# A change to a kernel

A Trainium2 kernel in raw Bass. Each change is traced through the code before it is run; then its result is given, and at the end why.

## The inputs

From the reference program:

~~~python
D_MODEL = 1024
BATCH = 1
SEQ = 256
DEPTH = 2
CTX_LEN = 256
GRID_W = 64
N_EVEN = (DEPTH + 1) // 2
N_ODD = DEPTH // 2
EPS = 1e-6
MLA_HEADS = 8
QK_NOPE = 64
QK_ROPE = 32
QK_HEAD = QK_NOPE + QK_ROPE
V_HEAD = 64
Q_LORA = 256
KV_LORA = 128
MLA_WIDTH = MLA_HEADS * V_HEAD
ROPE_BASE = 10000.0
ATTN_BLOCK = 128
S5_WIDTH = 512
S5_GROUP = 16
S5_GROUPS = S5_WIDTH // S5_GROUP
S5_STATE = 64
S5_MIN_STEP = 1e-3
S5_MAX_STEP = 1e-1
EVEN_IN = Q_LORA + KV_LORA + QK_ROPE + S5_WIDTH
EVEN_OUT = MLA_WIDTH + S5_WIDTH
HY_WIDTH = D_MODEL
FILT_EMB = 33
FILT_BANDS = (FILT_EMB - 1) // 2
FILT_HIDDEN = 64
SHORT_CONV = 3
HY_MIN_DECAY = -math.log(1e-2) / 1.5
HY_MAX_DECAY = -math.log(1e-2) / 0.3
N_EXPERTS = 64
TOP_K = 6
EXPERT_FF = 256
SHARED_FF = 256
ROUTE_SCALE = 2.5
MOE_BLOCK = 256
kernel_name = 'hybrid_mla_s5_hyena_moe_prefix_dit'
~~~

The reference program's inputs, by name, type and shape:

~~~text
x: float32 [1, 256, 1024]
c: float32 [1, 1024]
ctx: float32 [1, 256, 1024]
c_ctx: float32 [1024]
ada_w: float32 [2, 1024, 6144]
ada_b: float32 [2, 6144]
ev_w_in: float32 [1, 1024, 928]
mla_q_norm: float32 [1, 256]
mla_w_uq: float32 [1, 256, 768]
mla_kv_norm: float32 [1, 128]
mla_w_ukv: float32 [1, 128, 1024]
mla_q_qknorm: float32 [1, 96]
mla_k_qknorm: float32 [1, 96]
s5_lam_re: float32 [1, 2, 32, 64]
s5_lam_im: float32 [1, 2, 32, 64]
s5_log_step: float32 [1, 2, 32]
s5_b_re: float32 [1, 2, 32, 64, 16]
s5_b_im: float32 [1, 2, 32, 64, 16]
s5_c_re: float32 [1, 2, 32, 16, 64]
s5_c_im: float32 [1, 2, 32, 16, 64]
s5_d: float32 [1, 512]
s5_glu_w: float32 [1, 512, 512]
s5_glu_b: float32 [1, 512]
ev_w_out: float32 [1, 1024, 1024]
hy_w_in: float32 [1, 1024, 3072]
hy_conv_w: float32 [1, 3, 3072]
hy_conv_b: float32 [1, 3072]
hy_f_w1: float32 [1, 33, 64]
hy_f_b1: float32 [1, 64]
hy_f_w2: float32 [1, 64, 64]
hy_f_b2: float32 [1, 64]
hy_f_w3: float32 [1, 64, 2048]
hy_f_freq: float32 [1, 64]
hy_bias: float32 [1, 1024]
hy_w_out: float32 [1, 1024, 1024]
moe_router_w: float32 [2, 1024, 64]
moe_router_b: float32 [2, 64]
moe_w_gate: float32 [2, 64, 1024, 256]
moe_w_up: float32 [2, 64, 1024, 256]
moe_w_down: float32 [2, 64, 256, 1024]
moe_sh_gate: float32 [2, 1024, 256]
moe_sh_up: float32 [2, 1024, 256]
moe_sh_down: float32 [2, 256, 1024]
~~~

## The kernel

This version passes the check below. Parts that the changes do not touch are left out, as marked.

~~~python
import math
from contextlib import ExitStack
import numpy as np
import concourse.bass as bass
from concourse import mybir
F32 = mybir.dt.float32
U32 = mybir.dt.uint32
BF16 = mybir.dt.bfloat16
ALU = mybir.AluOpType
ACT = mybir.ActivationFunctionType
AX = mybir.AxisListType
P = 128
D = 1024
KD = D // P
# ... lines 15 to 28 left out
NE, TOPK, FF = 64, 6, 256
# ... lines 30 to 32 left out
RING, FIRST_SLOT, SHARED = 6, 3, 2
S, HALF = 64, 32
STATIC = 4
FIXED = STATIC + 1
PAIRS = STATIC // 2
NG = PAIRS + (NE - STATIC) // 3
BIG = STATIC + NG - PAIRS
TRIPLES = NG - PAIRS
LATE = 8
# ... lines 42 to 45 left out
SPLIT = 3
# ... lines 47 to 52 left out
WEXP = KD * FF * 2 + (FF // P) * D
# ... lines 54 to 74 left out
def columns_of(n):
    if n < PAIRS:
        return [(2 * n, slice(0, S)), (2 * n + 1, slice(S, 2 * S))]
    c = STATIC + 3 * (n - PAIRS)
# ... lines 79 to 81 left out
def group_of(c):
    return c // 2 if c < STATIC else PAIRS + (c - STATIC) // 3
class Chain:
    def __init__(self, eng, semaphore, sem):
        self.eng, self.own, self.sem, self.n, self.counts = eng, semaphore, sem, 0, {}
# ... lines 87 to 94 left out
def program(nc, A):
    with ExitStack() as ctx:
        sems = {}
        def sem(name):
            if name not in sems:
                sems[name] = ctx.enter_context(nc.semaphore(name))
            return sems[name]
# ... lines 102 to 184 left out
        sql = (at(rk + 1536, 512), at(rl + 128, 512))
        sqh = tiles(rl + 640, 3, 512, QKH)
        est = at(r_h, 4096).rearrange("p (s r t) -> p s r t", r=2, t=NT5)
        ys = at(r_h, 1024).rearrange("p (t g c) -> p t g c", t=T5, c=C5)
        stb = at(ri, XCH * NT5).rearrange("p (s r g) -> p s r g", r=2, g=GP)
        yT = at(rl, 1024).rearrange("p (i t c) -> p i t c", i=4, t=T5)
        zT = tiles(ra + 4096, 4, L)
        def s5(name):
            a, w = S5P[name]
            v = at(rh + a, w)
            return v if w == NT5 else v.rearrange("p (t c) -> p t c", c=C5)
        def sm(i, n=1):
            return at(ri + NT5 * i, NT5 * n)
        pw = at(ri + NT5 * 30, 18 * NT5).rearrange("p (r j t) -> p r j t", r=2, j=9)
        fb = at(ri + NT5 * 48, 2 * NT5 * C5).rearrange("p (r t c) -> p r t c", r=2, c=C5)
        tmp5 = ri + NT5 * 81
        bt_tmp = at(rj, 4 * TW).rearrange("p (g j c) -> p g j c", g=4, c=C5)
        rs0 = at(rj, 512)
        td = at(rj, GP * C5, 2 * C5).rearrange("p (i q c) -> p i q c", q=4, c=C5)
        td4 = at(rj + GP * C5, 4 * C5).rearrange("p (i c) -> p i c", c=C5)
        m1 = r_free
        m2 = m1 + RING * WEXP
        wring = at(m1, RING * WEXP).rearrange("p (b n) -> p b n", b=RING)
        rows_of, picked = tiles(m2, 2, D), at(m2 + 2 * D, D)
        xgT = tiles(r_h + KD * L, KD, P)
        m3 = m2 + 3 * D
        yb = at(m3, 3 * D // 2).bitcast(BF16).rearrange("p (s n) -> p s n", s=3)
        yr = at(r_row, D)
        sgs, hTs = at(m3, 2 * L), tiles(r_cst + CST["cos"][0], 2, L)
        assert CST["sin"][0] == CST["cos"][0] + L
        m4 = m3 + 3 * D // 2
        oh = at(m4, L).bitcast(BF16).rearrange("p (b t) -> p b t", b=2)
        sg, hh = at(m4 + L, FF), at(m4 + L + FF, FF)
        hT2 = tiles(m4 + L + 2 * FF, 2, P)
        r_mc = m4 + L + 2 * FF + 2 * P
        ov_oh = at(m2 + D, L, S)
        r_sel = r_mc + NMCST
        r_keep = r_h + KD * L + KD * P
        selg = at(r_keep, 2 * SG * S).bitcast(BF16).rearrange("p (t g s) -> p t g s", t=2, g=SG)
        sel = at(r_sel, 4 * S).rearrange("p (b t s) -> p b t s", b=2, t=2)
        r_tab = r_sel + 4 * S
        pos = tiles(r_tab, 2, NE)
        rt = at(r_tab + 2 * NE, 4 * NE).rearrange("p (t e c) -> p t e c", t=2, c=2)
        wtab = at(r_tab + 6 * NE, NG)
        tokf = at(r_tab + 6 * NE + NG, NG)
        flags = at(r_flag, 2, 1).bitcast(U32)
        ib = at(r_tab + 8 * NE, 1, S).bitcast(U32)
        ov = at(r_tab + 8 * NE + 8, 16, S)
        order = at(r_tab + 8 * NE + 24, NE, 1).bitcast(U32)
        iota_last = at(r_tab + 9 * NE + 24, S)
        hot = [tiles(a, 2, P) for a in (r_sel, r_tab + 10 * NE + 24)]
        assert r_tab + 10 * NE + 24 + 2 * P <= rz
        def rt_at(i, n):
            base, first = (r_row, 0) if i < 16 else (r_keep + 8 * NE, 16) if i < 24 else (m2 + 2 * D, 24)
            return at(base + NE * (i - first), n)
        rw = rt_at(24, KD * NE).rearrange("p (k t) -> p k t", k=KD)
        lt = rt_at(32, L)
        folded = rt_at(36, NE)
        NR = 4
        unsorted = rt_at(24, 2 * P).rearrange("p (k t) -> p k t", k=2)
        unsorted_t = rt_at(28, 2 * P).rearrange("p (k t) -> p k t", k=2)
        sorting = rt_at(32, P)
        loads, ahead = rt_at(34, NE), rt_at(35, NE)
        rank_at = rt_at(37, NE)
        own, rank, count, extent, crowded = (rt_at(0, NE)[:, i:i + 1] for i in range(5))
        oh_last = at(r_sel, L)
        rparts = rt_at(16, NE * NR).bitcast(BF16).rearrange("p (t e c) -> p t e c", t=2, c=NR)
        def mcst(name, i=0, n=None):
            a, w = MCST[name]
            return at(r_mc + a + i, w if n is None else n)
        def gate_up(slot, k):
            return wring[:, slot, k * 2 * FF:(k + 1) * 2 * FF]
        def w_down(slot, f, c):
            a = 2 * KD * FF + f * D + c * 512
            return wring[:, slot, a:a + 512]
        def down_aside(c):
            return c % RING == SHARED + RING - FIRST_SLOT and c < 2 * RING
        def w_down_of(c, f, half):
            a = r_h + f * D + half * 512
            return at(a, 512) if down_aside(c) else w_down(slot_of(c), f, half)
# ... lines 265 to 275 stand in the diff
            return li * loads(TRIPLES - 1) + loads(t)
        def triple_loads(t, li):
            def loads(last):
                return sum(2 if split_gate_up(c) else 1 for i in range(t % 2, last + 1, 2)
                           for c in range(STATIC + 3 * i, STATIC + 3 * i + 3) if c >= FIXED)
            return li * loads(TRIPLES - 1) + loads(t)
        TABLES = 1 + NSETS
        def table_of(n, groups=1):
            a = L + 3 * NR * (n % SG)
            return ps[:, HT, a:a + 3 * NR * groups]
        def acc(k):
            return ps[:, ACC + k // 2, (k % 2) * L:(k % 2 + 1) * L]
        def most_tokens(li, eng):
            return eng.value_load(flags[:, li:li + 1], min_val=0, max_val=L + HALF)
        def overflow(eng, body, most, s=1):
            with eng.If(most > s * S):
                with eng.Fori(0, NE) as i:
                    body(s, i)
                if s < L // S:
                    overflow(eng, body, most, s + 1)
            eng.nop()
        h2 = m1 + 2 * WEXP
        h3 = m1 + 3 * WEXP
        hyw = at(m1 + WEXP, 3 * 4096).rearrange("p (b k n) -> p b k n", b=3, k=KD)
        hyo = tiles(m1, KD, D)
        zt = tiles(m1 + 8192, KD, L)
        x0 = tiles(m1 + 10240, KD, L)
        xvs = tiles(h3, 2 * KD, L)
        pp = at(h3 + 4096, 2 * 4 * L).rearrange("p (b i t) -> p b i t", b=2, i=4)
        zs = tiles(h3 + 6144, 2, HYW)
        hf = tiles(h3 + 8192, 4, HYW)
        HR, HS = tiles(h3 + 12288, 2, HYW), tiles(h3 + 14336, 2, HYW)
        YR, YS = tiles(m2, 2, HYW), tiles(m2 + 2048, 2, HYW)
        zd = YS
        hsq = tiles(h3 + 12288, 4, HYW)
        ytmp, ZR, ZS = (tiles(h3 + 8192 + 1024 * i, 2, HYW // 2) for i in (0, 1, 3))
        f_w3 = at(m1 + 2048, 2048, FH)
        f_w1 = at(m1 + 4096, FH, FE)
        f_w2 = at(m1 + 4096 + FH, FH, FH)
        hid = tiles(m1 + 4096 + 2 * FH, 2, L, FH)
        hsc = m1 + 4096 + 2 * FH + 2 * L
        hns = at(m2 + 5120, 8)
        HC = {"fc": h3 + 16384, "fs": h3 + 16640, "zemb": h3 + 17408, "ic": m2 + 4096, "is": m2 + 4608, "decay": m1}
        assert h3 + 17408 + L <= m2 and hsc + 4 * L <= m1 + WEXP and m2 + 5128 <= r_mc
        def hcst(name, k=2, rows=P):
            v = at(HC[name], HCST[name][1], rows)
            return v if k == 1 else v.rearrange("p (k t) -> p k t", k=k)
        HYP = (2, 4, 3, 5, 0, 1)
        odd_part = [at(h3 + 16896, 512), at(h3 + 17664, 512)]
        def by_parity(name):
            return tiles(HC[name], 2, P)
        def row_bank(t, j):
            return (4, 5, 6, (1, 3)[t])[j]
        ada_sums = [at(h3 + 6144 + ADC * k, ADC) for k in range(4)]
        row_pick = at(h3 + 18176, 4 * GROUP - 2)
        def short(c):
            return x0[:, c] if c < KD else xvs[:, c - KD]
        def scol(li, j, k, m=0):
            return mod[:, li, j, k, m:m + 1]
        score_bank = (0, 1, 5)
        KEY_SUM = tuple(range(9, 17))
        def ada_chunk(pe, i):
            c, first, last_one = (i - FIRST, FIRST, LATER - 1) if i < LATER else (i - LATER, LATER + 1, NADC - 1)
            if i == LATER + 1:
                pe.wait_ge(sem("modc_ready"), 1)
            elif i == NADC - 1:
                pe.wait_ge(sem("ada_mm"), NADC - 1)
                for k in range(4):
                    a = 2 * (GROUP - 1 - 2 * k)
                    pe.matmul(ps[32 * k:32 * k + 2 * GROUP, 7, :], row_pick[:, a:a + 2 * GROUP], ada_sums[k], start=False, stop=False, skip_group_check=True)
            for half in range(2):
                pe.wait_ge(sem(f"ada_in{half}"), 16 * (i - FIRST + 1))
                for k in range(4):
                    a = 2 * (GROUP - 1 - c)
                    last = pe.matmul(ps[32 * k:32 * k + 2 * GROUP, 7, :], scz[:, 4 * half + k, a:a + 2 * GROUP], ada_half(i, half)[:, k],
                                     start=i == first and half == 0, stop=i == last_one and half == 1, skip_group_check=True)
                last.then_inc(sem("ada_used" if half == 0 else "ada_mm"), 1)
        def ada_turn(pe, n):
            pe.wait_ge(sem("adrow_ready"), 2 + n)
            for j in range(4):
# ... lines 356 to 366 left out
            h, t = n // 2, n % 2
            act.wait_ge(sem("pT_mm"), n + 1)
            if h >= 2:
                act.wait_ge(sem("pv_mm"), h // 2)
            ch.then(f(pT[:, h % 2, :, t * P:(t + 1) * P], ps[:, 2 + n % 2, :].rearrange("p (k q) -> p k q", k=4), ACT.Copy), "pT_ready")
        def attend_out(dve, ch, p):
            dve.wait_ge(sem("pv_mm"), p + 1)
            ch.then(dve.tensor_copy(att[:, p], ps[:, 4, 0:L]), "att_ready")
        def est_done(b):
            return (13, 14, 19, 20, 21, 22, 23, 24)[b]
        def head_tile(h, of_keys):
            return (h % 4, h // 4) if of_keys else (h // 2, h % 2)
        block = ctx.enter_context(nc.Block())
        @block.sync
        def _(sp):
            def load(dst, src, name, n=16):
                sp.dma_start(dst, src).then_inc(sem(name), 16)
            def ada_load(i):
                if i == FIRST:
                    sp.wait_ge(sem("ada_mm"), 1)
                elif i == SECOND:
                    sp.wait_ge(sem("kk_mm"), 2)
                for half in range(2):
                    if i > FIRST:
                        sp.wait_ge(sem("ada_used" if half == 0 else "ada_mm"), i - FIRST if half == 0 else i)
                    load(ada_half(i, half), A["ada_w"][i][:, 4 * half:4 * half + 4], f"ada_in{half}")
            load(at(r_cols, NCOLS), A["cols"], "small_in")
            load(at(r_cst, NCST), A["cst"], "small_in")
            load(xT, A["xT"], "x_in")
            load(at(rh, NS5P), A["s5p"], "s5p_in")
            load(cx, A["ctxT"], "ctx_in")
            for i in range(FIRST):
                load(ada_first[i], A["ada_w"][i], f"ada_c{i}")
            load(w_in[:, :, 0:UOFF], A["w_in"][:, :, 0:UOFF], "win_in")
            load(w_in[:, :, UOFF:], A["w_in"][:, :, UOFF:], "uw_in")
            load(w_uq, A["w_uq"], "uw_in")
            load(w_ukv, A["w_ukv"], "uw_in")
            for i in range(FIRST, SECOND):
                ada_load(i)
            sp.wait_ge(sem("u_evicted"), 4)
            load(scr["u_scr"].rearrange("(i p) t c -> p i (t c)", p=P), u_sb.rearrange("p i t c -> p i (t c)"), "uscr_out")
            sp.wait_ge(sem("uscr_out"), 16)
            for t in range(T5):
                load(U[t * C5:(t + 1) * C5], scr["u_scr"][:, t].rearrange("(g p) c -> p g c", p=C5), "U_in")
            ada_load(SECOND)
            sp.wait_ge(sem("s5_tables"), 6)
            for q in range(4):
                load(scr["k_scr"].rearrange("r (i q) n -> r i q n", q=4)[:, :, q], kk[32 * q:32 * q + 32].rearrange("p i j c -> p i (j c)"), "kscr_out")
            for i in range(SECOND + 1, FILL_AT):
                ada_load(i)
            sp.wait_ge(sem("kscr_out"), 64)
            sp.wait_ge(sem("bt_turned"), 16)
            for t in range(T5):
                for g2 in range(2):
                    load(toep[t * C5:(t + 1) * C5].rearrange("p (g b) m -> p g b m", b=2)[:, :, g2],
                         scr["k_scr"][g2 * C5:(g2 + 1) * C5, :, (T5 - 1 - t) * C5:(2 * T5 - 1 - t) * C5], "toep_in")
                if t == 3:
                    ada_load(FILL_AT)
            for i in range(FILL_AT + 1, LATER - 1):
                ada_load(i)
            load(w_att[0], A["ev_w_out"][:, 0:1], "wout_in")
            load(w_att[1], A["ev_w_out"][:, 1:4], "wout_in")
            ada_load(LATER - 1)
            sp.wait_ge(sem("pv_mm"), HEADS // 2)
            sp.wait_ge(sem("wout_in"), 32)
            load(glu_w, A["glu_w"], "wout_in")
            load(w_s5, A["ev_w_out"][:, 4:], "wout_in")
            def first_experts(li, experts):
                for e in experts:
                    load(wring[:, slot_of(e)], A["w_experts"][li, e], f"w_pair{min(e // 2, 1)}")
            def moe_loads(li):
                sp.wait_ge(sem("x_mixed"), KD * (li + 1))
                load(rw, A["router_w"][li], "rw_in")
                load(rt_at(0, NE), A["router_b"][li:li + 1].broadcast_to([P, NE]), "rw_in")
                load(at(r_mc, NMCST), A["mcst"], "rw_in")
                first_experts(li, (3, 4))
                def expert_at(c):
                    return sp.value_load(order[0:1, c:c + 1], min_val=0, max_val=NE - 1)
                GUW = 2 * KD * FF
                FRONT = GUW // 2
# ... lines 447 to 453 stand in the diff
                        part = slice(0, FRONT) if front else slice(FRONT, GUW)
                        load(wring[:, slot_of(c), part], A["w_experts"][li, experts[c]][:, part], f"w_gu{t % 2}")
                def half_loads(columns, experts, t, down):
                    part, name = (slice(GUW, WEXP), f"w_dn{t % 2}") if down else (slice(0, GUW), f"w_gu{t % 2}")
                    for c in columns:
                        if c - RING >= 0:
                            sp.wait_ge(sem("dn_mm" if down else "gu_mm"), li * (DOWNS if down else NG) + group_of(c - RING) + 1)
                        else:
                            sp.wait_ge(sem("sh_gu"), 2 * (li + 1))
                        if down and down_aside(c - RING) and not down_aside(c):
                            sp.wait_ge(sem("sh_down"), li + 1)
                        load(at(r_h, 2 * D) if down and down_aside(c) else wring[:, slot_of(c), part], A["w_experts"][li, experts[c]][:, part], name)
                sp.wait_ge(sem("tables_ready"), TABLES * li + 1)
                first = {c: expert_at(c) for c in range(FIXED, STATIC + 6)}
                half_loads((5,), first, 0, False)
                half_loads((5,), first, 0, True)
                for front in (True, False):
                    gate_up_part((6,), first, 0, front)
                    gate_up_part((7,), first, 1, front)
                half_loads((6,), first, 0, True)
                half_loads((7,), first, 1, True)
                gate_up_part((8, 9), first, 1, True)
                gate_up_part((8, 9), first, 1, False)
                half_loads((8, 9), first, 1, True)
# ... lines 478 to 484 stand in the diff
                        continue
                    if whole(t):
                        for c in triple:
                            sp.wait_ge(sem("dn_mm"), li * DOWNS + group_of(c - RING) + 1)
                            load(wring[:, slot_of(c)], A["w_experts"][li, experts[c]], f"w_gu{t % 2}")
                        continue
                    half_loads(triple, experts, t, False)
                    half_loads(triple, experts, t, True)
                if li == 0:
                    sp.wait_ge(sem("hscr_out"), 16)
                    sp.wait_ge(sem("dn_mm"), NG - 1)
                    for n in range(3):
                        load(hyw[:, n], A["hy_w_in"][HYP[n]], f"hyw_in{n}")
                sp.wait_ge(sem("dn_mm"), (li + 1) * DOWNS)
                sp.wait_ge(sem("hscr_out"), 16 * (li + 1))
                def more(s, i):
                    sp.wait_ge(sem(f"ov_d{li}"), i * OVD + OVD * NE * (s - 1) + 1)
                    e = sp.value_load(order[0:1, bass.ds(i, 1)], min_val=0, max_val=NE - 1)
                    sp.dma_start(wring[:, 0], A["w_experts"][li, e]).then_inc(sem(f"ov_w{li}"), 16)
                overflow(sp, more, most_tokens(li, sp))
            sp.wait_ge(sem("y_mm"), 1)
            load(wring[:, SHARED], A["w_shared"][0], "w_shared")
            first_experts(0, (0,))
            sp.wait_ge(sem("ada_mm"), LATER)
            first_experts(0, (1,))
            sp.wait_ge(sem("att_mm"), 1)
            first_experts(0, (2,))
            moe_loads(0)
            sp.wait_ge(sem("moe_x"), KD)
            def load_by_parity(a, name, width):
                for q in range(2):
                    for k in range(2):
                        src = HCST[name][0] + k * (HCST[name][1] // 2)
                        load(at(a + q * width, width)[64 * k:64 * k + 64], A["hcst"][q::2, src:src + width], "fw_in")
            load(at(HC["zemb"], L), A["hcst"][:, HCST["zemb"][0]:HCST["zemb"][0] + L], "fw_in")
            load(f_w1, A["f_w1"], "fw_in")
            load(f_w2, A["f_w2"], "fw_in")
            ada_load(LATER)
            load(f_w3, A["f_w3"], "fw_in")
            for name in ("ic", "is"):
                load(at(HC[name], L), A["hcst"][:, HCST[name][0]:HCST[name][0] + L], "fw_in")
            for name, width in (("decay", HYW), ("fc", P), ("fs", P)):
                load_by_parity(HC[name], name, width)
            for n in range(3, 6):
                ada_load(LATER + 2 * n - 5)
                sp.wait_ge(sem("hy_proj"), n - 2)
                load(hyw[:, n % 3], A["hy_w_in"][HYP[n]], f"hyw_in{n % 3}")
                ada_load(LATER + 2 * n - 4)
            ada_load(NADC - 1)
            sp.wait_ge(sem("hy_proj"), 4)
            sp.wait_ge(sem("hf_ready"), 8)
            load(hyo, A["hy_w_out"], "hyo_in")
            sp.wait_ge(sem("filter_mm"), 14 + 1)
            sp.wait_ge(sem("conv_done"), 6)
            load(wring[:, SHARED], A["w_shared"][1], "w_shared")
            first_experts(1, range(3))
            moe_loads(1)
            for q in range(4):
                sp.wait_ge(sem("moe_x"), KD + 2 * (q + 1))
                load(A["out"][:, 2 * q:2 * q + 2], xT[:, 2 * q:2 * q + 2], "out_done")
            sp.wait_ge(sem("out_done"), 64)
        @block.gpsimd
        def _(pool):
            ch = Chain(pool, sem("pool_chain"), sem)
            ch.then(pool.memset(ones, 1.0), "ones_ready")
            pads = at(r_pad, 1)
            ch(pool.memset(pick2, 0.0))
            ch.then(pool.memset(pick2[:, 1:2], 1.0), "ones_ready")
            A8, B8 = tiles(tmp5, 2, NT5), tiles(tmp5 + 64, 2, NT5)
            t1, t2 = tiles(tmp5 + 128, 2, NT5), tiles(tmp5 + 192, 2, NT5)
            tt = pool.tensor_tensor
            pool.wait_ge(sem("kvl_evicted"), 4)
            pool.wait_ge(sem("proj_mm"), 8)
            ch.then(pool.tensor_copy(kh[NOPE:QKH], krl[NOPE:QKH].unsqueeze(1).broadcast_to([ROPE, HEADS, 2 * L])), "kr_copied")
            def squared(out_a, out_b, a, b):
                ch(tt(t1, a, a, ALU.mult))
                ch(tt(t2, b, b, ALU.mult))
                ch(tt(tmp_a, a, b, ALU.mult))
                ch(tt(out_b, tmp_a, tmp_a, ALU.add))
                ch(tt(out_a, t1, t2, ALU.subtract))
# ... lines 565 to 607 left out
        def _(pe):
# ... lines 609 to 820 left out
                if p >= 1:
                    pe.wait_ge(sem("att_ready"), p)
                for k in range(4):
                    for h in (2 * p, 2 * p + 1):
                        rows = slice((h % 2) * VH, (h % 2 + 1) * VH)
                        last = mm(ps[rows, 4, 0:L], vt[:, k, h * VH:(h + 1) * VH], pT[:, h % 2, k], k == 0, k == 3)
                last.then_inc(sem("pv_mm"), 1)
            def s5_outputs(p):
                def out_of(i, g):
                    return ps[XCH * i:XCH * (i + 1), 3 + g % 2, p * TW:(p + 1) * TW]
                pair = (2 * p, 2 * p + 1)
                for g in pair:
                    for i in range(4):
                        mm(out_of(i, g), U[:, 8 * i + g, XCH:2 * XCH], toep[:, 8 * i + g], True, False)
                for d in range(2):
                    j0 = 1 - d
                    for r, tab in ((0, ctr), (1, ctn)):
                        for i in range(4):
                            for g in pair:
                                rows, gp = slice((g % 2) * N5, (g % 2 + 1) * N5), (8 * i + g) // 2
                                states = st[rows, 2:2 + XCH, r, 2 * gp] if d == 0 else stb[rows, :, r, gp]
                                last = mm(out_of(i, g), states, tab[rows, gp, d, j0:j0 + T5].rearrange("p j c -> p (j c)"), False, d == 1 and r == 1)
                return last
            scores(0)
            scores(1)
            for n in range(2 * HEADS):
                if n + 2 < 2 * HEADS:
                    scores(n + 2)
                pe.wait_ge(sem("prob_ready"), n + 1)
                if n >= 2:
                    pe.wait_ge(sem("pT_ready"), n - 1)
                for k in range(4):
                    last = pe.transpose(ps[:, 2 + n % 2, k * P:(k + 1) * P], prob[:, n % 3, k * P:(k + 1) * P], ident)
                last.then_inc(sem("pT_mm"), 1)
                if n % 3 == 0 and n > 0:
                    ada_chunk(pe, FILL_AT + n // 3 - 1)
                if n % 4 == 0 and n > 0:
                    attend(n // 4 - 1)
            attend(HEADS // 2 - 1)
            pe.wait_ge(sem("pT_ready"), 2 * HEADS)
            pe.wait_ge(sem("att_ready"), HEADS // 2)
            def attention_part(j):
                for k in range(4):
                    last = mm(ps[:, j // 2, (j % 2) * L:(j % 2 + 1) * L], w_att[min(k, 1)][:, max(k - 1, 0), j * P:(j + 1) * P], att[:, k], j % 2 == 0 and k == 0, False, skip=True)
                return last
            pe.wait_ge(sem("wout_in"), 32)
            attention_part(0)
            ada_turn(pe, 0)
            attention_part(1)
            pe.wait_ge(sem("scan_done"), 2)
            pe.wait_ge(sem("toep_in"), 16 * 2 * T5)
            for p in range(4):
                last = s5_outputs(p)
                if p == 1:
                    attention_part(2)
                elif p == 2:
                    attention_part(3)
                    attention_part(4)
            last.then_inc(sem("y_mm"), 1)
            attention_part(5)
            pe.wait_ge(sem("y_evicted"), 1)
            pe.wait_ge(sem("y_evicted_act"), 1)
            for t in range(T5):
                last = pe.transpose(ps[:, 5 + t // 4, (t % 4) * P:(t % 4 + 1) * P], ys[:, t].rearrange("p g c -> p (g c)"), ident)
            last.then_inc(sem("turned_mm"), 1)
            attention_part(6)
            pe.wait_ge(sem("z_ready"), 2)
            pe.wait_ge(sem("wout_in"), 16 * 4)
            for j in range(4):
                for k in range(4):
                    last = mm(ps[:, 5 + j // 2, (j % 2) * L:(j % 2 + 1) * L], glu_w[:, k, j * P:(j + 1) * P], zT[:, k], k == 0, k == 3)
                last.then_inc(sem("glu_mm"), 1)
            attention_part(7).then_inc(sem("att_mm"), 1)
            pe.wait_ge(sem("s5_out"), 4)
            for j in range(KD):
                for k in range(4, KD):
                    last = mm(ps[:, j // 2, (j % 2) * L:(j % 2 + 1) * L], w_s5[:, k - 4, j * P:(j + 1) * P], zT[:, k - 4], False, k == KD - 1, skip=True)
                last.then_inc(sem("mix_mm"), 1)
            def moe_pe(li):
                def turn(out, in_, one, first):
# ... lines 901 to 906 stand in the diff
                            last.then_inc(sem("gu_front"), 1)
                    return last
                def down_of(n, halves=range(2)):
                    for half in halves:
                        for f in range(2):
                            for c, rows in column_tiles(n):
                                last = mm(ps[rows, DN + half, :], hT2[:, f, rows], w_down_of(c, f, half), f == 0, f == 1)
                    return last
                def pick_rows(n):
                    pe.wait_ge(sem("hot_ready"), li * NG + n + 1)
                    for half in range(2):
                        for t in range(2):
                            last = mm(ps[:, DN + half, :], hot[n % 2][:, t], rows_of[:, t, half * 512:(half + 1) * 512], t == 0, t == 1)
                    last.then_inc(sem("picked_mm"), 1)
                def turn_rows(n):
                    pe.wait_ge(sem("picked_act"), li * NG + n + 1)
                    pe.wait_ge(sem("picked_dve"), li * NG + n + 1)
                    for k in range(KD):
                        last = turn(ps[:, DN + k // 4, (k % 4) * P:(k % 4 + 1) * P], picked[:, k * P:(k + 1) * P], ident, k == 0)
                    last.then_inc(sem("tx_mm"), 1)
                def to_tokens(n, ks):
                    for k in ks:
                        for s in range(3):
                            last = mm(acc(k), yb[:, s, k * P:(k + 1) * P], oh[:, n % 2], n == 0 and s == 0 and k in (2, 4, 6), False, skip=True)
                    return last
                def last_to_tokens(ks):
                    for k in ks:
                        last = mm(acc(k), yr[:, k * P:(k + 1) * P], oh_last, False, True, skip=True)
                    return last
                token_norms((4, 22)[li], (4, 0)[li], 2 * li)
                pe.wait_ge(sem("rw_in"), 48 * (li + 1))
                for k in range(KD):
                    pe.wait_ge(sem("hx_ready"), 2 * KD * li + k + 1)
                    last = mm(ps[NE * (k % 2):NE * (k % 2 + 1), 5, 0:L], rw[:, k], hX[:, k], k < 2, k >= KD - 2, skip=True)
                last.then_inc(sem("logits"), 1)
                def rows_turned(n):
                    t, c = n // 2, n % 2
                    for k in range(4):
                        last = pe.transpose(ps[:, n, k * P:(k + 1) * P], hX[:, 4 * c + k, t * P:(t + 1) * P], ident)
                    last.then_inc(sem("hrow_mm"), 1)
                rows_turned(0)
                pe.wait_ge(sem("route_copied"), 6 * li + 1)
                for t in range(2):
                    last = mm(ps[:, 5, L + t * NE:L + (t + 1) * NE], lt[:, t * P:(t + 1) * P], folded, True, True)
                last.then_inc(sem("logits"), 1)
                for n in range(1, 4):
                    rows_turned(n)
                pe.wait_ge(sem("w_shared"), 16 * (li + 1))
                def shared_gate_up(c, ks=range(KD)):
                    for k in ks:
                        last = mm(ps[:, 6 + c // 2, (c % 2) * L:(c % 2 + 1) * L], gate_up(SHARED, k)[:, c * P:(c + 1) * P], hX[:, k], k == 0, k == KD - 1)
                    return last
                def find_tokens(q):
                    pe.wait_ge(sem("sel_ready"), li * NSETS + q + 1)
                    for n in range(SG * q, min(SG * (q + 1), NG)):
                        c, m = columns_of(n)[0][0], len(columns_of(n))
                        for t in range(2):
                            last = mm(table_of(n)[:, 0:NR * m], selg[:, t, n % SG], rparts[:, t, c:c + m].rearrange("p e c -> p (e c)"), t == 0, t == 1, skip=True)
                    last.then_inc(sem("tab_mm"), 1)
                def shared_down(k):
                    for f in range(2):
                        last = mm(acc(k), w_down(SHARED, f, k // 4)[:, (k % 4) * P:(k % 4 + 1) * P], hTs[:, f], k == 0 and f == 0, False, skip=True)
                    return last
                shared_gate_up(0)
                pe.wait_ge(sem("route"), 4 * li + 1)
                pe.wait_ge(sem("route_copied"), 6 * li + 5)
                m0, m1_ = rt_at(10, NE), rt_at(11, NE)
                mm(ps[:, 0, 0:NE], mcst("tri"), m0, True, True)
                mm(ps[:, 0, NE:2 * NE], ones, m0, True, False)
                mm(ps[:, 0, NE:2 * NE], mcst("tri"), m1_, False, True)
                mm(ps[:, 0, 2 * NE:3 * NE], ones, m0, True, False)
                mm(ps[:, 0, 2 * NE:3 * NE], ones, m1_, False, True).then_inc(sem("route_mm"), 1)
                shared_gate_up(1, range(0, 4))
                pe.wait_ge(sem("route"), 4 * li + 2)
                for t in range(2):
                    last = pe.transpose(ps[:, 3, t * P:(t + 1) * P], unsorted[:, t], ident)
                last.then_inc(sem("hrow_mm"), 1)
                shared_gate_up(1, range(4, KD)).then_inc(sem("sh_gu"), 1)
                pe.wait_ge(sem("route"), 4 * li + 3)
                mm(ps[0:1, 2, 2 * P:2 * P + NE], mcst("tok", 0, 1), sorting[:, 0:NE], True, True)
                pe.wait_ge(sem("route_copied"), 6 * (li + 1))
                for t in range(2):
                    last = mm(ps[:, 2, t * P:(t + 1) * P], unsorted_t[:, t], sorting, True, True)
                last.then_inc(sem("route_mm"), 1)
                pe.wait_ge(sem("route"), 4 * (li + 1))
                mm(ps[0:1, 0, 3 * NE:4 * NE], extent, ident[:, 0:NE], True, True).then_inc(sem("route_mm"), 1)
                shared_gate_up(2)
                pick_rows(0)
                find_tokens(0)
                turn_rows(0)
                shared_gate_up(3).then_inc(sem("sh_gu"), 1)
                def filler(n, ks):
                    return to_tokens(n - 1, ks)
                def shared_part(n, last):
                    ks = ((0,), (1,)) if n == 0 else ((2, 3), (4,)) if n == 3 else ((5, 6), (7,)) if n == 4 else ((), ())
                    for k in ks[last]:
                        ins = shared_down(k)
                        if k == KD - 1:
                            ins.then_inc(sem("sh_down"), 1)
                for n in range(NG):
                    t = n - PAIRS
                    if n + 1 < NG and picked_ahead(n + 1):
                        pe.wait_ge(sem("y_act"), 2 * (li * NG + n) - 1)
                        pe.wait_ge(sem("y_dve"), 2 * (li * NG + n) - 1)
                        pick_rows(n + 1)
# ... lines 1012 to 1018 stand in the diff
                        pe.wait_ge(sem("h_done"), li * NG + n)
                    gate_up_of(n).then_inc(sem("gu_mm"), 1)
                    if n == 0:
                        pe.wait_ge(sem("sh_hidden"), li + 1)
                    else:
                        pe.wait_ge(sem("oh_ready"), li * NG + n)
                        pe.wait_ge(sem("y_dve"), 2 * (li * NG + n))
                    if n >= 1:
                        filler(n, range(0, 4))
                    if n + 1 < NG and not picked_ahead(n + 1):
                        pick_rows(n + 1)
                    if n >= 1:
                        filler(n, range(4, 6))
                    shared_part(n, 0)
                    if n < NSETS:
                        pe.wait_ge(sem("tables_ready"), TABLES * li + 2 + n)
                    pe.wait_ge(sem("h_done"), li * NG + n + 1)
                    for f in range(2):
                        last = turn(ps[:, HT, f * P:(f + 1) * P], hh[:, f * P:(f + 1) * P], ident, f == 0)
                    last.then_inc(sem("ht_mm"), 1)
                    if n + 1 < NG:
                        turn_rows(n + 1)
                    if n >= 1:
                        filler(n, range(6, KD)).then_inc(sem("sc_mm"), 1)
                    shared_part(n, 1)
                    pe.wait_ge(sem("hT_ready"), li * NG + n + 1)
                    if n + 1 < NG:
                        pe.wait_ge(sem("xt_act"), li * NG + n + 2)
                        pe.wait_ge(sem("xt_dve"), li * NG + n + 2)
                    if t >= 0 and not whole(t):
                        pe.wait_ge(sem(f"w_dn{t % 2}"), 16 * down_loads(t, li))
                    if n == NG - 1:
                        down_of(n, (0,)).then_inc(sem("dn_mm"), 1)
                        down_of(n, (1,)).then_inc(sem("dn_mm"), 1)
                        break
                    down_of(n).then_inc(sem("dn_mm"), 1)
                    if n + 1 < NSETS:
                        find_tokens(n + 1)
                most = most_tokens(li, pe)
                pe.wait_ge(sem("oh_ready"), (li + 1) * NG)
                pe.wait_ge(sem("y_dve"), 2 * (li + 1) * NG)
                last_to_tokens((0, 1)).then_inc(sem("sc_mm"), 1)
                last_to_tokens((2, 3)).then_inc(sem("sc_mm"), 1)
                pe.wait_ge(sem("y_act"), 2 * (li + 1) * NG)
                last_to_tokens((4, 5)).then_inc(sem("sc_mm"), 1)
                last_to_tokens((6, 7)).then_inc(sem("sc_mm"), 1)
                def more(s, i):
                    ovd, ovp = sem(f"ov_d{li}"), sem(f"ov_p{li}")
                    base = NE * (s - 1)
                    pe.wait_ge(ovd, i * OVD + OVD * base + OV_SEL)
                    for t in range(2):
                        last = mm(ps[0:S, HT, 0:2], sel[:, 0, t], sel[:, 1, t, 0:2], t == 0, t == 1)
                    last.then_inc(ovp, 1)
                    pe.wait_ge(sem(f"ov_q{li}"), i * 16 + 16 * (base + 1))
                    for k in range(KD):
                        last = turn(ps[:, DN + k // 4, (k % 4) * S:(k % 4 + 1) * S], rows_of[0:S, 0, k * P:(k + 1) * P], ident[0:S, 0:S], k == 0)
                    last.then_inc(ovp, 1)
                    pe.wait_ge(sem(f"ov_w{li}"), i * 16 + 16 * (base + 1))
                    pe.wait_ge(ovd, i * OVD + OVD * base + OV_TURNED)
                    for k in range(KD):
                        last = mm(ps[0:S, GU, :], xgT[:, k, 0:S], gate_up(0, k), k == 0, k == KD - 1)
                    last.then_inc(ovp, 1)
                    pe.wait_ge(ovd, i * OVD + OVD * base + OV_HIDDEN)
                    for f in range(2):
                        last = turn(ps[:, HT, f * S:(f + 1) * S], hh[0:S, f * P:(f + 1) * P], ident[0:S, 0:S], f == 0)
                    last.then_inc(ovp, 1)
                    pe.wait_ge(ovd, i * OVD + OVD * base + OV_HIDDEN_TURNED)
                    for c in range(2):
                        for f in range(2):
                            last = mm(ps[0:S, DN + c, :], hT2[:, f, 0:S], w_down(0, f, c), f == 0, f == 1)
                    last.then_inc(ovp, 1)
                    pe.wait_ge(ovd, i * OVD + OVD * base + OV_ROWS)
                    for k in range(KD):
                        last = mm(acc(k), yr[0:S, k * P:(k + 1) * P], ov_oh, False, True, skip=True)
                    last.then_inc(ovp, 1)
                overflow(pe, more, most)
            moe_pe(0)
            def filter_rows(t):
                for j in range(4):
                    if j == 3:
# ... lines 1099 to 1436 left out
        def _(dve):
# ... lines 1438 to 1545 left out
            def chunk_table(i):
                part, step = i // 6, i % 6
                d, gs = part // 2, slice(8 * (part % 2), 8 * (part % 2) + 8)
# ... lines 1549 to 1664 left out
            def moe_dve(li):
# ... lines 1666 to 1669 left out
                ch(dve.tensor_copy(rank_at[:, 0:STATIC], mcst("iota", 0, STATIC)))
                placed = rank_at[:, STATIC:].rearrange("p (g m) -> p g m", m=3)
                ch(dve.tensor_copy(placed[:, :, 0], mcst("iota", STATIC, BIG - STATIC)))
# ... lines 1673 to 1732 left out
                def one_hots(q):
                    a, b = max(SG * q, PAIRS), min(SG * (q + 1), NG)
                    if q == 0:
                        ch(tt(selg[:, :, 0:PAIRS].rearrange("p t g (h s) -> p t (g h) s", h=2), mcst("iota").unsqueeze(1).unsqueeze(1).broadcast_to([P, 2, STATIC, S]),
                              pos[:, :, 0:STATIC].unsqueeze(3).broadcast_to([P, 2, STATIC, S]), ALU.is_equal))
# ... lines 1738 to 1745 left out
                def tables(q):
# ... lines 1747 to 1752 left out
                    if a < PAIRS:
                        ch(dve.tensor_reduce(wtab[S + HALF:, a:PAIRS], tab[S + HALF:, 0:PAIRS - a, NR + 1:2 * NR], AX.X, AD))
                    t = max(a, PAIRS)
                    ch.then(dve.tensor_reduce(wtab[S + HALF:, t:b], tab[S + HALF:, t - a:, 2 * NR + 1:3 * NR], AX.X, AD), "tables_ready")
                def hot_columns(n):
                    c = columns_of(n)[0][0]
                    if n < PAIRS:
# ... lines 1760 to 1790 left out
                small = pos[:, :, STATIC:].rearrange("p t (g m) -> p t g m", m=3)[:, :, :, 1:3]
# ... lines 1792 to 2031 left out
def laid_out(i):
# ... lines 2033 to 2071 left out
    return {
# ... lines 2073 to 2081 left out
        "w_experts": weights(i["moe_w_gate"], i["moe_w_up"], i["moe_w_down"]),
        "w_shared": weights(i["moe_sh_gate"], i["moe_sh_up"], i["moe_sh_down"]),
    }
def kernel(**inputs):
# ... lines 2086 to 2089 left out
    A = {k[3:]: nc.dram_tensor(k, v.shape, mybir.dt.from_np(v.dtype), kind="ExternalInput").ap() for k, v in arrays.items()}
    A["out"] = nc.dram_tensor("out_x", (P, KD, L), F32, kind="ExternalOutput").ap()
    program(nc, A)
# ... lines 2093 to 2095 left out
~~~

## The check

Each version is built for the chip and then run in the instruction-level simulator with its race detector on. The run must end, and the outputs must be finite and agree with the reference within bounds. A version can fail by a data race, a semaphore race, a deadlock, NaN or inf, wrong values, a read of memory that it has not written, or a refusal by the build. The simulator fills memory that was never written with NaN and refuses most reads of bytes that still belong to an earlier tile.

## Change 1, to the kernel above

~~~diff
--- before.py
+++ after.py
@@ -265,11 +265,11 @@
         def slot_of(e):
             return (e + FIRST_SLOT) % RING
         def whole(t):
-            return LATE <= t < TRIPLES - 1
+            return LATE <= t < TRIPLES - 2
         def picked_ahead(n):
-            return LATE < n - PAIRS
+            return LATE < n - PAIRS < TRIPLES - 1
         def split_gate_up(c):
-            return RING <= c < STATIC + 9
+            return RING <= c < STATIC + 9 or c >= NE - 3
         def down_loads(t, li):
             def loads(last):
                 return sum(0 if whole(i) else 2 if i == 0 else 3 for i in range(t % 2, last + 1, 2))
@@ -447,7 +447,7 @@
                 def gate_up_part(columns, experts, t, front):
                     for c in columns:
                         n = group_of(c - RING)
-                        if front:
+                        if front and n < SPLIT:
                             sp.wait_ge(sem("gu_front"), li * SPLIT + n + 1)
                         else:
                             sp.wait_ge(sem("gu_mm"), li * NG + n + 1)
@@ -478,7 +478,7 @@
                 for t in range(2, NG - PAIRS):
                     triple = range(STATIC + 3 * t, STATIC + 3 * t + 3)
                     experts = {c: expert_at(c) for c in triple}
-                    if t == 2:
+                    if t in (2, TRIPLES - 1):
                         gate_up_part(triple, experts, t, True)
                         gate_up_part(triple, experts, t, False)
                         half_loads(triple, experts, t, True)
@@ -901,6 +901,8 @@
                     return mm(out, in_, one, True, True) if first else pe.transpose(out, in_, one)
                 def gate_up_of(n):
                     for k in range(KD):
+                        if n == NG - 1 and k == KD // 2:
+                            pe.wait_ge(sem(f"w_gu{(TRIPLES - 1) % 2}"), 16 * triple_loads(TRIPLES - 1, li))
                         for c, rows in column_tiles(n):
                             last = mm(ps[rows, GU, :], xgT[:, k, rows], gate_up(slot_of(c), k), k == 0, k == KD - 1)
                         if n < SPLIT and k == KD // 2 - 1:
@@ -1012,7 +1014,7 @@
                     if t < 0:
                         pe.wait_ge(sem(f"w_pair{n}"), 16 * (2, 3)[n] * (li + 1))
                     else:
-                        pe.wait_ge(sem(f"w_gu{t % 2}"), 16 * triple_loads(t, li))
+                        pe.wait_ge(sem(f"w_gu{t % 2}"), 16 * (triple_loads(t, li) - (3 if n == NG - 1 else 0)))
                     pe.wait_ge(sem("xt_act"), li * NG + n + 1)
                     pe.wait_ge(sem("xt_dve"), li * NG + n + 1)
                     if n >= 1:
~~~

### Trace

**Step 1, the hunks.** Constants: NE=64, STATIC=4, PAIRS=2, NG=22, TRIPLES=20, RING=6, SPLIT=3, FIXED=5.
- `whole(t)` now covers 8..17 instead of 8..18. Triple 18 (n=20, columns 58-60) becomes a half-loaded triple.
- `picked_ahead(n)` now excludes t=19. Rows for n=21 are picked later, into PSUM banks DN and DN+1.
- `split_gate_up(c)` gains columns 61-63. This changes counts on `w_gu1`.
- `gate_up_part` waits on `gu_front` only for n<SPLIT, otherwise on `gu_mm`.
- SP loads triple 19 with fronts, then backs, then downs.
- `gate_up_of(21)` gains a wait on `w_gu1` at k=4.
- The wait before `gate_up_of(21)` is lowered by three loads.

**Step 2, counts on the gate-up semaphores.** Does the count match the issued loads? For odd triples, t=1 has columns 7, 8, 9, all split, so 6. Triples 3, 5, ..., 17 give 8*3=24. Triple 19 gives 6. The total is 36, or 576 at li=0 and 1152 at li=1. SP issues six pieces for triple 19: three in the `True` call and three in the `False` call. For even triples, t=0 gives 1+2=3, t=2 gives 6, and 4..18 give 24, making 33. Triple 18 issues three gate-up loads through `half_loads`. The totals agree.

**Step 3, counts on the down semaphores.** `loads` in `down_loads` now adds 3 for i=18 on `w_dn0`. SP reaches `half_loads(triple, experts, 18, True)` and issues three there. PE takes `if t >= 0 and not whole(t)` and waits for `16 * down_loads(t, li)`. For t=19, `w_dn1` keeps its three. For t=10 `whole` is still true, with no down load and no wait. The counts agree in both layers because the same function supplies the per-layer total.

**Step 4, ring slots.** Could a new load overwrite weights still in use? Column 61 uses slot (61+3)%6=4, column 62 slot 5, and column 63 slot 0. Their predecessors 55, 56 and 57 all belong to n=2+17=19. Since n is not below 3, front and back both wait on `gu_mm` >= li*22+20, after `gate_up_of(19)`. The downs wait on `dn_mm` >= li*DOWNS+20, after the down matmuls of n=19. Columns 58-60 use slots 1, 2, 3, whose previous columns 52-54 are n=18. They wait for `gu_mm` 19 and `dn_mm` 19. Every overwrite is covered. The early calls are unaffected: columns 6, 7 have n=0, columns 8, 9 have n=1, and columns 10-12 have n=2, all using `gu_front` as before.

**Step 5, deadlock.** Can SP block a load that PE needs first? SP waits for `gu_mm` 19, then `dn_mm` 19, for triple 18. Both come from n=18, whose whole loads were issued earlier. It then waits for `gu_mm` 20 and `dn_mm` 20 from n=19, served by triple 17. PE at n=20 needs only triple 18's loads, already issued by then. At n=21 the front and back loads come before the downs. No cycle appears in the printed lines.

**Step 6, the halves of the data.** GUW=2*8*256=4096 and FRONT=2048. `gate_up(slot, k)` covers k*512 to (k+1)*512, so k=0..3 lies exactly in the front and k=4..7 in the back. The mid-loop wait precedes k=4 and demands the full 36 loads (li=0). The back reads are properly covered.

**Step 7, the first wait at n=21.** What does `16 * (triple_loads(t, li) - 3)` prove? At li=0 it is 16*33=528. Before triple 19's loads the count is 30*16=480. The intention is that the three fronts supply the next 48. SP runs:
`gate_up_part(triple, experts, t, True)`
`gate_up_part(triple, experts, t, False)`
Both name `w_gu{t % 2}`, hence `w_gu1`. The front wait is `gu_mm` >= 20 and the back wait is the same value. Nothing between them waits for a front load to land. All six DMAs can therefore be in flight, offering 96 increments towards 576, while PE wakes at 528.

Does issue order on SP close this? The Trainium skill, in "DMA: Bandwidth & Descriptors", says completion is not FIFO per issuing engine, and that two in-flight DMAs sharing one semaphore can satisfy an intermediate threshold before the earlier one has fully landed. Here some engines may post +1 for back pieces while another engine still owes a front piece. The value 528 can thus be a mixture of front and back increments. PE would then read `gate_up(4, 0)` or another front slice before its data is complete.

**Step 8, is some other ordering hidden there?** The following PE waits are `xt_act`, `xt_dve` and `h_done`, which concern activations and not `w_gu1`. The k=4 wait comes after the k=0..3 reads. The SP down loads use `w_dn1` and wait for `dn_mm` 20, which says nothing about fronts. The race stays open.

**Step 9, contrast with the ordinary parity scheme.** Does a threshold elsewhere share that defect? Triple 17's wait is 16*30. Triple 19's loads start only after `gu_mm` 20, incremented after PE passed that very wait. So no later increment can help meet it. Likewise, split triples 1 and 2 wait for all of their pieces, and triple t+2 starts only after the gate-up matmuls of triple t: column 13 (t=3) waits for group_of(7), n=3, which is triple 1. The reduced threshold alone has later increments competing.

**Step 10, late picking of n=21.** At n=20 the ahead branch is skipped. `pick_rows(21)` runs after the waits on `oh_ready` and `y_dve` >= 2*(22li+20), and after `filler(n, range(0, 4))`, as in the non-ahead groups. `hot_ready` 22 still guards the pick. Whether ACT's reads of DN are finished there depends on omitted ACT lines; the printed lines do not decide it. The predicate is shared, so all of its users change together.

**Step 11, SP's Hyena loads.** `hyw` covers 12288 elements from m1+WEXP, with WEXP=6144, hence slots 1 and 2. Those hold columns 58 and 59, whose down matmuls finish at `dn_mm` 21. The wait `NG - 1` is 21. This closes for the changed triple 18.

**Step 12, forecast.** Counts, slots and progress hold. The certain defect is the 528 threshold on `w_gu1` (1104 at li=1), which either front or back DMA increments can meet. The race detector should report it as a semaphore race. The associated weight reads could also be named a data race, ranked second. Wrong values are less likely, because simulated transfers may happen to land in order.

Verdict before the run: it fails with a semaphore race (chance of passing: 8 in 100).

### Result

The version failed with a semaphore race.

~~~text
SemaphoreRace: PE (I-6762) waits for semaphore $136 w_gu1 >= 528, which can be met by SP (I-1238) (incremented it to 496), SP (I-1244) (incremented it to 512), SP (I-1250) (incremented it to 528) and also by SP (I-1256) (incremented it to 544), SP (I-1262) (incremented it to 560), SP (I-1268) (incremented it to 576): on hardware the wait may pass after either.
~~~

## Trying a fix

Step 7 found it: SP I-1238, I-1244, I-1250 are the fronts (496 to 528 on `w_gu1`), I-1256 to I-1268 the backs that can replace them. Fronts need their own count; `w_shared`, idle by then, supplies it without another semaphore. `split_gate_up` must then count backs only.

~~~diff
--- before.py
+++ after.py
@@ -270,5 +270,5 @@
             return LATE < n - PAIRS < TRIPLES - 1
         def split_gate_up(c):
-            return RING <= c < STATIC + 9 or c >= NE - 3
+            return RING <= c < STATIC + 9
         def down_loads(t, li):
             def loads(last):
@@ -453,5 +453,5 @@
                             sp.wait_ge(sem("gu_mm"), li * NG + n + 1)
                         part = slice(0, FRONT) if front else slice(FRONT, GUW)
-                        load(wring[:, slot_of(c), part], A["w_experts"][li, experts[c]][:, part], f"w_gu{t % 2}")
+                        load(wring[:, slot_of(c), part], A["w_experts"][li, experts[c]][:, part], "w_shared" if front and t == TRIPLES - 1 else f"w_gu{t % 2}")
                 def half_loads(columns, experts, t, down):
                     part, name = (slice(GUW, WEXP), f"w_dn{t % 2}") if down else (slice(0, GUW), f"w_gu{t % 2}")
@@ -954,5 +954,5 @@
                 for n in range(1, 4):
                     rows_turned(n)
-                pe.wait_ge(sem("w_shared"), 16 * (li + 1))
+                pe.wait_ge(sem("w_shared"), 16 * (4 * li + 1))
                 def shared_gate_up(c, ks=range(KD)):
                     for k in ks:
@@ -1014,6 +1014,8 @@
                     if t < 0:
                         pe.wait_ge(sem(f"w_pair{n}"), 16 * (2, 3)[n] * (li + 1))
+                    elif n == NG - 1:
+                        pe.wait_ge(sem("w_shared"), 16 * 4 * (li + 1))
                     else:
-                        pe.wait_ge(sem(f"w_gu{t % 2}"), 16 * (triple_loads(t, li) - (3 if n == NG - 1 else 0)))
+                        pe.wait_ge(sem(f"w_gu{t % 2}"), 16 * triple_loads(t, li))
                     pe.wait_ge(sem("xt_act"), li * NG + n + 1)
                     pe.wait_ge(sem("xt_dve"), li * NG + n + 1)
~~~

Per layer `w_shared` takes one shared load and three fronts: PE waits for 16 and 64, then 80 and 128. The fronts follow `gu_mm` 20, after the shared wait; layer 1's shared load follows the front wait. `w_gu1` takes 33 loads per layer, so the wait at k=4 asks for 528 and 1056, all backs included. The remaining risk is a left-out user of `w_shared`, or the changed row picking in left-out ACT and DVE lines. Chance of passing: 83 in 100.

The patched version passed the check.

The run confirms that the separate front count cures the race, in a build not run on a chip. Dropping `c >= NE - 3` only restores the count of one `w_gu1` load per column. The mid-loop wait and the front-before-back loads stay, and no order is added among triple 19's loads. The forecast rightly leaves other users of `w_shared` to left-out lines.

## Why change 1 failed

Where only DMAs raise the semaphore, as here, an increment that a wait does not count is safe only if it is ordered after that wait or after the counted increments; the backs were ordered after neither. Before the change, triple 19 raised `w_gu1` by three whole gate-up loads, and PE waited for the full total, so nothing was left to compete.

A chip could be harmed too. The Trainium skill's "DMA: Bandwidth & Descriptors" describes stale data on trn2 from two in-flight DMAs on one semaphore. PE could multiply by unfinished front weights.

The trace in hindsight. Step 7 decided it, with the right base, threshold and total.

Step 9 has one false claim, "triple t+2 starts only after the gate-up matmuls of triple t". For t=0, the front of column 10 waits for `gu_front` 3, which `gate_up_of(2)` raises after k=3, so only half of those matmuls need have finished. The conclusion holds, because PE passed its `w_gu0` wait before them.

Step 10 rests on left-out ACT lines. The patched version keeps that `picked_ahead`, so its pass clears the doubt for the checker only.

The data race that step 12 ranks second, front weights read before they land, follows from the same threshold. The patched version does not have it.

To carry over. When a wait counts only some of the DMAs that raise its semaphore, as with the first part of a split load, check that every other increment is ordered after the wait or after the counted increments. Otherwise a threshold below the total does not identify which of them landed.
